# A change to a kernel

A Trainium2 kernel in Tile. Each change is traced through the code before it is run; then its result is given, and at the end why.

## The inputs

From the reference program:

~~~python
D_MODEL = 1024
BATCH = 1
SEQ = 256
DEPTH = 1
DEC_BATCH = 1
DEC_SEQ = 1024
PAST_LEN = 128
BRANCH_WIDTH = D_MODEL // 2
N_BRANCH = 4
SSD_HEAD_DIM = 64
SSD_HEADS = BRANCH_WIDTH // SSD_HEAD_DIM
SSD_GROUPS = 2
SSD_STATE = 64
SSD_CONV = 5
SSD_CHUNK = 128
SSD_CONV_CH = BRANCH_WIDTH + 2 * SSD_GROUPS * SSD_STATE
POOL_WINDOWS = (2, 4, 8, 16)
POOL_GROUPS = 4
POOL_GROUP_DIM = BRANCH_WIDTH // POOL_GROUPS
SGU_CHUNK = 128
SGU_GROUPS = 4
SGU_GROUP_DIM = BRANCH_WIDTH // SGU_GROUPS
GLA_HEADS = 4
GLA_KEY_DIM = 64
GLA_VAL_DIM = BRANCH_WIDTH // GLA_HEADS
GLA_GATE_RANK = 16
GLA_GATE_NORMALIZER = 16.0
GLA_CHUNK = 64
D_FF = 4 * D_MODEL
RMS_EPS = 1e-6
COL_SIZES = (BRANCH_WIDTH, SSD_CONV_CH, 2 * SSD_HEADS,
             BRANCH_WIDTH,
             BRANCH_WIDTH, BRANCH_WIDTH,
             GLA_HEADS * GLA_KEY_DIM, GLA_HEADS * GLA_KEY_DIM,
             BRANCH_WIDTH, BRANCH_WIDTH, 2 * GLA_GATE_RANK,
             N_BRANCH * D_MODEL)
~~~

The reference program's inputs, by name, type and shape:

~~~text
x_prompt: float32 [1, 256, 1024]
x_sample: float32 [1, 1024, 1024]
norm_mix_pre: float32 [1, 1024]
w_in: float32 [1, 1024, 8496]
ssd_conv_w: float32 [1, 5, 768]
ssd_conv_b: float32 [1, 768]
ssd_a_log: float32 [1, 2, 8]
ssd_dt_bias: float32 [1, 2, 8]
ssd_d: float32 [1, 8]
ssd_norm: float32 [1, 512]
pool_w: float32 [1, 4, 128, 128]
pool_scale: float32 [1, 512]
sgu_norm: float32 [1, 512]
sgu_w: float32 [1, 4, 128, 128]
sgu_b: float32 [1, 4, 128]
gla_gate_w2: float32 [1, 2, 16, 256]
gla_gate_b: float32 [1, 2, 256]
gla_norm: float32 [1, 512]
w_branch: float32 [1, 4, 512, 1024]
w_out: float32 [1, 1024, 1024]
norm_mix_post: float32 [1, 1024]
norm_ffn_pre: float32 [1, 1024]
w_ff1: float32 [1, 1024, 4096]
w_ff2: float32 [1, 4096, 1024]
norm_ffn_post: float32 [1, 1024]
~~~

## The kernel

This version passes the check below.

~~~python
from contextlib import ExitStack
import numpy as np
import concourse.bass as bass
import concourse.tile as tile
from concourse import mybir
from concourse._compat import with_exitstack
F32 = mybir.dt.float32
F32R = mybir.dt.float32r
U32 = mybir.dt.uint32
AF = mybir.ActivationFunctionType
ALU = mybir.AluOpType
AX = mybir.AxisListType
D = 1024
NTOK = 1280
NT = 10
CH = ((0, 256), (256, 512), (768, 512))
CT = ((0, 2), (2, 4), (6, 4))
SEQS = ((0, 2), (2, 10))
EPS = 1e-6
DFF = 4096
TCKW = dict()
EARLY = (0,)
ORDER = (0, 2, 1, 3)
GK_FILL = 4
SSD_FILL = (5, 5, 14)
GLA_FILL = (1.5, 16, 2, 4, 2, 7)
SGU_FILL = (15, 2, 4)
SMALL = {}
_off = 0
for _n, _w in (("conv_w", 30), ("conv_b", 6), ("dt_bias", 16), ("a_log", 16), ("ssd_d", 8),
               ("pool_scale", 4), ("gla_b", 4), ("gla_norm", 4)):
    SMALL[_n] = (_off, _w)
    _off += _w
NSMALL = _off
ROWS = {}
_off = 0
for _n, _w in (("mix_pre", 1024), ("mix_post", 1024), ("ffn_pre", 1024), ("ffn_post", 1024),
               ("ssd_norm", 512), ("sgu_norm", 512), ("sgu_b", 512)):
    ROWS[_n] = (_off, _w)
    _off += _w
NROWS = _off
Z_U = 0
XBC_U = Z_U + 8
MISC_U = XBC_U + 12
Q_U = MISC_U + 2
K_U = Q_U + 4
V_U = K_U + 4
R_U = V_U + 8
SV_U = R_U + 8
SU_U = SV_U + 8
PL_U = SU_U + 8
GATE_U = PL_U + 8
BR_U = GATE_U + 64
OUT_U = BR_U + 32
FF1_U = OUT_U + 16
FF2_U = FF1_U + 64
NUNITS = FF2_U + 64
@with_exitstack
def encoder_kernel(ctx, tc, x, wu, small, rows, w2, sguw, poolw, consts, y):
    nc = tc.nc
    PS = bass.MemoryType.PSUM
    PE, ACT, DVE, POOL, SP = nc.tensor, nc.scalar, nc.vector, nc.gpsimd, nc.sync
    def pool(name, bufs=1, **kw):
        return tc.alloc_tile_pool(name=name, bufs=bufs, reuse_waits="tile", **kw)
    dram = ctx.enter_context(tc.tile_pool(name="dram", bufs=1, space=bass.MemoryType.DRAM))
    cp = pool("const")
    hp = pool("h8")
    wp = pool("w")
    pmm = pool("pmm", space=PS)
    pmx = pool("pmx", space=PS)
    def mm_ps():
        return pmm.tile([128, 512], F32, tag="mm", name="mm", bufs=4)
    def mx_ps():
        return pmx.tile([128, 512], F32, tag="mx", name="mx", bufs=4)
    cst = cp.tile([128, 4, 128], F32, name="cst")
    SP.dma_start(out=cst, in_=consts)
    ident, maskf, maskb, ones = (cst[:, i, :] for i in range(4))
    sm = cp.tile([128, NSMALL], F32, name="sm")
    SP.dma_start(out=sm, in_=small)
    mh = cp.tile([128, 16], F32, name="mh")
    POOL.memset(mh, -0.5)
    def smv(name):
        o, w = SMALL[name]
        return sm[:, o:o + w]
    def row(name):
        o, w = ROWS[name]
        return rows[0, o:o + w].partition_broadcast(128)
    def rstd_of(p, ss, n, count, eps, name):
        ms = p.tile([128, n], F32, tag=name + "ms", name=name + "ms", bufs=2)
        DVE.tensor_scalar(out=ms, in0=ss, scalar1=1.0 / count, scalar2=eps, op0=ALU.mult, op1=ALU.add)
        rs = p.tile([128, n], F32, tag=name + "rs", name=name + "rs", bufs=2)
        POOL.tensor_tensor(out=rs, in0=ms, in1=mh[:, 0:n], op=ALU.pow)
        return rs
    def wload(u, hi=None, lo=None):
        raw = wp.tile([128, 512], F32, tag="raw", name="raw", bufs=3)
        SP.dma_start(out=raw, in_=wu[u])
        if hi is None:
            hi = wp.tile([128, 512], F32R, tag="w", name="whi", bufs=16)
            lo = wp.tile([128, 512], F32R, tag="w", name="wlo", bufs=16)
        ACT.copy(out=hi, in_=raw)
        DVE.tensor_tensor(out=lo, in0=raw, in1=hi.bitcast(F32), op=ALU.subtract)
        return hi, lo
    class WA:
        def __init__(self, u0, nk):
            self.nk = nk
            self.u = [wload(u0 + i) for i in range(nk // 4)]
        def get(self, p, k):
            return self.u[k // 4][p][:, (k % 4) * 128:(k % 4 + 1) * 128]
    class WB:
        def __init__(self, u0, nk, places=None):
            self.nk = nk
            self.u = [wload(u0 + i, *(places[i] if places else ())) for i in range(nk)]
        def get(self, p, k):
            return self.u[k][p]
    PASSES = ((0, 0), (0, 1), (1, 0))
    def gemm_a(ps, w, act, c, n):
        j, last = 0, 3 * w.nk - 1
        for k in range(w.nk):
            for a, b in PASSES:
                PE.matmul(ps[:, :n], w.get(a, k), act.rhs(b, k, c), start=j == 0, stop=j == last)
                j += 1
    def gemm_b(ps, w, act, t):
        j, last = 0, 3 * w.nk - 1
        for k in range(w.nk):
            for a, b in PASSES:
                PE.matmul(ps, act.lhs(b, k, t), w.get(a, k), start=j == 0, stop=j == last)
                j += 1
    class Acts:
        def __init__(self, name, cs=(0, 1, 2)):
            self.name = name
            self.t = [[None] * 5, [None] * 5]
            self.add(cs)
        def add(self, cs):
            for c in cs:
                for p in range(2):
                    for g in range(1 if c == 0 else 2):
                        self.t[p][2 * c - 1 + g if c else 0] = hp.tile(
                            [128, 4, 512] if c else [128, 8, 256], F32R, tag="h8", name=f"{self.name}{p}{c}{g}", bufs=10)
        def rhs(self, p, k, c):
            if c == 0:
                return self.t[p][0][:, k, :]
            return self.t[p][2 * c - 1 + k // 4][:, k % 4, :]
        def lhs(self, p, k, t):
            c = 0 if t < 2 else 1 if t < 6 else 2
            o = (t - CT[c][0]) * 128
            return self.rhs(p, k, c)[:, o:o + 128]
        def put(self, p, g, t):
            c = 0 if t < 2 else 1 if t < 6 else 2
            o = (t - CT[c][0]) * 128
            if c == 0:
                return self.t[p][0][:, 4 * g:4 * g + 4, o:o + 128]
            return self.t[p][2 * c - 1 + g][:, :, o:o + 128]
    def transpose_in(act, src, t):
        for g in range(2):
            tp = mx_ps()
            for i in range(4):
                k = 4 * g + i
                PE.transpose(tp[:, i * 128:(i + 1) * 128], src[:, k, :], ident)
            tp3 = tp.rearrange("p (a b) -> p a b", a=4)
            ACT.copy(out=act.put(0, g, t), in_=tp3)
            DVE.tensor_tensor(out=act.put(1, g, t), in0=tp3, in1=act.put(0, g, t).bitcast(F32), op=ALU.subtract)
    brd = [[dram.tile([4, 128, NTOK], F32, name=f"br{n}{p}") for p in "hl"] for n in range(4)]
    def put_tile(n, t, bh, bl):
        for p, b in enumerate((bh, bl)):
            SP.dma_start(out=brd[n][p][:, :, t * 128:t * 128 + 128].rearrange("k p t -> p k t"),
                         in_=b.bitcast(F32).rearrange("p (k t) -> p k t", k=4))
    ev = pool("ev", side="right")
    hT = Acts("hT")
    p0 = pool("p0")
    g0 = p0.tile([128, D], F32, name="g0")
    SP.dma_start(out=g0, in_=row("mix_pre"))
    for t in range(NT):
        xt = p0.tile([128, D], F32, name="xt", bufs=3)
        SP.dma_start(out=xt, in_=x[t * 128:(t + 1) * 128, :])
        xn = p0.tile([128, D], F32, name="xn", bufs=2)
        ss = p0.tile([128, 1], F32, name="ss", bufs=2)
        ACT.activation(out=xn, in_=xt, func=AF.Square, accum_out=ss)
        rs = rstd_of(p0, ss, 1, D, EPS, "n0")
        DVE.scalar_tensor_tensor(out=xn, in0=xt, scalar=rs, in1=g0, op0=ALU.mult, op1=ALU.mult)
        transpose_in(hT, xn.rearrange("p (k b) -> p k b", k=8), t)
    p0.release()
    def halves(ps, w, n, mm):
        j, last = 0, 3 * w.nk - 1
        for k in range(w.nk):
            for a, b in PASSES:
                mm(ps, w, a, b, k, j == 0, j == last)
                j += 1
            if k % 2:
                yield 6 * n / 2400.0
    def stream_a(w, evac):
        for c, (c0, n) in enumerate(CH):
            ps = mm_ps()
            yield from halves(ps, w, n, lambda ps, w, a, b, k, st, sp: PE.matmul(
                ps[:, :n], w.get(a, k), hT.rhs(b, k, c), start=st, stop=sp))
            evac(ps, c, c0, n)
    def stream_b(w, evac):
        for t in range(NT):
            ps = mm_ps()
            yield from halves(ps, w, 512, lambda ps, w, a, b, k, st, sp: PE.matmul(
                ps, hT.lhs(b, k, t), w.get(a, k), start=st, stop=sp))
            evac(ps, t)
    def scratch(name, n):
        return [dram.tile([128, 512], F32, name=f"{name}{i}") for i in range(n)]
    zd, svd = (scratch(nm, NT) for nm in ("zd", "svd"))
    vd, rd = (dram.tile([NT, 128, 512], F32, name=nm) for nm in ("vd", "rd"))
    qd, kd = ([dram.tile([128, NTOK], F32, name=f"{nm}{i}") for i in range(2)] for nm in "qk")
    sud, pld = (dram.tile([4, 128, NTOK], F32, name=nm) for nm in ("sud", "pld"))
    gtd = [[scratch(f"gtd{n}{d}", 3) for d in range(8)] for n in EARLY]
    def ev1(name):
        return ev.tile([128, 512], F32, tag="e1", name=name, bufs=3)
    def scaled(ps, n, mul):
        e = ev1("se")
        ACT.mul(out=e[:, :n], in_=ps[:, :n], mul=mul)
        return e
    def silu2(ps, n):
        th = ev1("th")
        ACT.activation(out=th[:, :n], in_=ps[:, :n], func=AF.Tanh, scale=0.5)
        DVE.scalar_tensor_tensor(out=th[:, :n], in0=th[:, :n], scalar=1.0, in1=ps[:, :n], op0=ALU.add, op1=ALU.mult)
        return th
    def gelu2(ps, n):
        a = ev1("ga")
        ACT.activation(out=a[:, :n], in_=ps[:, :n], func=AF.Square, scale=float(np.sqrt(0.044715)))
        DVE.scalar_tensor_tensor(out=a[:, :n], in0=a[:, :n], scalar=1.0, in1=ps[:, :n], op0=ALU.add, op1=ALU.mult)
        ACT.activation(out=a[:, :n], in_=a[:, :n], func=AF.Tanh, scale=float(np.sqrt(2.0 / np.pi)))
        DVE.scalar_tensor_tensor(out=a[:, :n], in0=a[:, :n], scalar=1.0, in1=ps[:, :n], op0=ALU.add, op1=ALU.mult)
        return a
    def tanh_half(ps, n):
        th = ev1("gt")
        ACT.activation(out=th[:, :n], in_=ps[:, :n], func=AF.Tanh, scale=0.5)
        return th
    tasks = []
    for dst, u0, mul in ((qd, Q_U, 0.125), (kd, K_U, 1.0)):
        for i in range(2):
            tasks.append((stream_a, WA, u0 + 2 * i, lambda ps, c, c0, n, d=dst[i], mul=mul: ACT.dma_start(
                out=d[:, c0:c0 + n], in_=scaled(ps, n, mul)[:, :n])))
    tasks.append((stream_b, WB, V_U, lambda ps, t: ACT.dma_start(out=vd[t], in_=scaled(ps, 512, 1.0))))
    tasks.append((stream_b, WB, R_U, lambda ps, t: SP.dma_start(out=rd[t], in_=silu2(ps, 512))))
    tasks.append((stream_b, WB, SV_U, lambda ps, t: SP.dma_start(out=svd[t], in_=gelu2(ps, 512))))
    for dsts, u0, f in ((sud, SU_U, gelu2), (pld, PL_U, lambda ps, n: scaled(ps, n, 1.0))):
        for g in range(4):
            tasks.append((stream_a, WA, u0 + 2 * g, lambda ps, c, c0, n, d=dsts[g], f=f: SP.dma_start(
                out=d[:, c0:c0 + n], in_=f(ps, n)[:, :n])))
    for i, n_b in enumerate(EARLY):
        for q in range(8):
            tasks.append((stream_a, WA, GATE_U + 16 * n_b + 2 * q, lambda ps, c, c0, n, d=gtd[i][q]: ACT.dma_start(
                out=d[c][:, :n], in_=tanh_half(ps, n)[:, :n])))
    def stream():
        w = tasks[0][1](tasks[0][2], 8)
        for i, (kind, load, u0, evac) in enumerate(tasks):
            nw = None
            for q, cost in enumerate(kind(w, evac)):
                if q == 3 and i + 1 < len(tasks):
                    nw = tasks[i + 1][1](tasks[i + 1][2], 8)
                yield cost
            w = nw
    pieces = stream()
    def fill(us):
        while us > 0:
            cost = next(pieces, None)
            if cost is None:
                return
            us -= cost
    w = WB(Z_U, 8)
    for t in range(NT):
        ps = mm_ps()
        gemm_b(ps, w, hT, t)
        SP.dma_start(out=zd[t], in_=silu2(ps, 512))
    order = ctx.enter_context(ExitStack())
    order.enter_context(tc.manual_schedule(engines={mybir.EngineType.PE}))
    sk = pool("sk")
    bc_cm = [sk.tile([128, NTOK + 4], F32, name=f"bccm{i}") for i in range(2)]
    b_tm = sk.tile([128, NT, 128], F32, name="b_tm")
    stb = sk.tile([128, NT, 256], F32, name="stb")
    cwh = sk.tile([128, 36], F32, name="cwh")
    ACT.mul(out=cwh, in_=sm[:, 0:36], mul=0.5)
    sv = pool("sv")
    def conv_gemm(i):
        w = WA(XBC_U + 2 * i, 8)
        pad = sv.tile([128, NTOK + 8], F32, name="pad", bufs=2)
        for a, b in ((0, 2), (258, 262), (1286, 1288)):
            POOL.memset(pad[:, a:b], 0.0)
        for c, (c0, n) in enumerate(CH):
            ps = mm_ps()
            gemm_a(ps, w, hT, c, n)
            o = 2 + c0 if c == 0 else 6 + c0
            ACT.copy(out=pad[:, o:o + n], in_=ps[:, :n])
        return pad
    w = WA(MISC_U, 8)
    misc = sv.tile([64, NTOK], F32, name="misc")
    for c, (c0, n) in enumerate(CH):
        ps = mm_ps()
        gemm_a(ps, w, hT, c, n)
        ACT.copy(out=misc[:, c0:c0 + n], in_=ps[0:64, :n])
    def s4(name):
        return sk.tile([128, 2, NT, 8], F32, name=name)
    def flat(a):
        return a.rearrange("p d t h -> p (d t h)")
    tp = mx_ps()
    for t in range(NT):
        PE.transpose(tp[:, t * 16:(t + 1) * 16], misc[32:48, t * 128:(t + 1) * 128], ident[32:48, 32:48])
    dtx, dt, dtt, dtu = s4("dtx"), s4("dt"), s4("dtt"), s4("dtu")
    for d in range(2):
        DVE.tensor_tensor(out=dtx[:, d], in0=tp[:, :160].rearrange("p (t e h) -> p e t h", t=NT, e=2)[:, d],
                          in1=smv("dt_bias")[:, 8 * d:8 * d + 8].unsqueeze(1).to_broadcast([128, NT, 8]), op=ALU.add)
    fx, fd, ft, fu = flat(dtx), flat(dt), flat(dtt), flat(dtu)
    ACT.activation(out=ft, in_=fx, func=AF.Abs)
    ACT.activation(out=ft, in_=ft, func=AF.Exp, scale=-1.0)
    DVE.tensor_scalar(out=fu, in0=ft, scalar1=1.0, scalar2=None, op0=ALU.add)
    ACT.activation(out=fd, in_=fu, func=AF.Ln)
    DVE.scalar_tensor_tensor(out=fd, in0=fx, scalar=0.0, in1=fd, op0=ALU.max, op1=ALU.add)
    DVE.scalar_tensor_tensor(out=ft, in0=fu, scalar=-1.0, in1=ft, op0=ALU.add, op1=ALU.subtract)
    DVE.reciprocal(out=fu, in_=fu)
    DVE.tensor_tensor(out=ft, in0=ft, in1=fu, op=ALU.mult)
    DVE.tensor_tensor(out=fd, in0=fd, in1=ft, op=ALU.subtract)
    ea = sk.tile([128, 16], F32, name="ea")
    ACT.activation(out=ea, in_=smv("a_log"), func=AF.Exp)
    for d in range(2):
        DVE.scalar_tensor_tensor(out=dtx[:, d], in0=dt[:, d], scalar=-1.0,
                                 in1=ea[:, 8 * d:8 * d + 8].unsqueeze(1).to_broadcast([128, NT, 8]),
                                 op0=ALU.mult, op1=ALU.mult)
    pad_b = conv_gemm(4)
    ps = mx_ps()
    PE.matmul(ps[:, 0:80], maskf, fx[:, 0:80], start=True, stop=True)
    PE.matmul(ps[:, 80:160], maskb, fx[:, 80:160], start=True, stop=True)
    PE.matmul(ps[:, 160:320], ones, fx, start=True, stop=True)
    acs, sdt, eacs = s4("acs"), dtt, dtu
    fa = flat(acs)
    ACT.copy(out=fa, in_=ps[:, 0:160])
    DVE.tensor_tensor(out=flat(sdt), in0=ps[:, 160:320], in1=fa, op=ALU.subtract)
    ACT.activation(out=flat(sdt), in_=flat(sdt), func=AF.Exp)
    DVE.tensor_tensor(out=flat(sdt), in0=flat(sdt), in1=fd, op=ALU.mult)
    ACT.activation(out=flat(eacs), in_=fa, func=AF.Exp)
    dec = sk.tile([128, 2, NT, 4], F32, name="dec")
    for g in range(2):
        ACT.activation(out=dec[64 * g:64 * g + 64].rearrange("p d t h -> p (d t) h"),
                       in_=ps[64 * g:64 * g + 64, 160:320].rearrange("p (q h) -> p q h", h=8)[:, :, 4 * g:4 * g + 4],
                       func=AF.Exp)
    acsd = [dram.tile([NT, 1024], F32, name=f"acsd{d}") for d in range(2)]
    pad_c = conv_gemm(5)
    for d in range(2):
        tp = mx_ps()
        PE.transpose(tp[0:80, 0:128], fa[:, 80 * d:80 * d + 80], ident)
        at = sk.tile([80, 128], F32, name="at", bufs=2)
        ACT.copy(out=at, in_=tp[0:80, 0:128])
        SP.dma_start(out=acsd[d].rearrange("t (h b) -> (t h) b", h=8), in_=at)
    def v8(a):
        return a.rearrange("p (h q) -> p h q", h=8)
    def bc8(a, n=64):
        return a.unsqueeze(2).to_broadcast([128, a.shape[1], n])
    def padt(t):
        return t * 128 if t < 2 else t * 128 + 4
    L = NTOK + 4
    xcm = [None] * 4
    for i in (4, 5, 0, 1, 2, 3):
        pad = pad_b if i == 4 else pad_c if i == 5 else conv_gemm(i)
        acc = bc_cm[i - 4] if i >= 4 else sv.tile([128, L], F32, name="xcm", bufs=4)
        DVE.tensor_scalar(out=acc, in0=pad[:, 0:L], scalar1=cwh[:, 5 * i:5 * i + 1], scalar2=cwh[:, 30 + i:31 + i],
                          op0=ALU.mult, op1=ALU.add)
        for k in range(1, 5):
            DVE.scalar_tensor_tensor(out=acc, in0=pad[:, k:k + L], scalar=cwh[:, 5 * i + k:5 * i + k + 1], in1=acc,
                                     op0=ALU.mult, op1=ALU.add)
        ACT.activation(out=pad[:, 0:L], in_=acc, func=AF.Tanh)
        DVE.scalar_tensor_tensor(out=acc, in0=pad[:, 0:L], scalar=1.0, in1=acc, op0=ALU.add, op1=ALU.mult)
        if i < 4:
            xcm[i] = acc
        elif i == 5:
            fill(4)
            for c, (t0, n) in enumerate(CT):
                tp = mx_ps()
                for q in range(n):
                    PE.transpose(tp[:, q * 128:(q + 1) * 128], bc_cm[0][:, padt(t0 + q):padt(t0 + q) + 128], ident)
                ACT.copy(out=b_tm[:, t0:t0 + n, :].rearrange("p a b -> p (a b)"), in_=tp[:, :n * 128])
    def chunk_state(ps, xs, d, t, p):
        sx = p.tile([128, 512], F32, name="sx", bufs=1)
        DVE.tensor_tensor(out=v8(sx), in0=v8(xs), in1=bc8(sdt[:, d, t, :]), op=ALU.mult)
        for g in range(2):
            PE.matmul(ps[64 * g:64 * g + 64, 0:256], b_tm[:, t, 64 * g:64 * g + 64], sx[:, 256 * g:256 * g + 256],
                      start=True, stop=True)
    def v2(a):
        return a.rearrange("p (g h) -> p g h", g=2)
    def v4(a):
        return a.rearrange("p (h q) -> p h q", h=4)
    xsd = scratch("xsd", NT)
    def token_major(t):
        tp = mx_ps()
        for i in range(4):
            PE.transpose(tp[:, i * 128:(i + 1) * 128], xcm[i][:, padt(t):padt(t) + 128], ident)
        xt = sv.tile([128, 512], F32, name="xst", bufs=2)
        ACT.copy(out=xt, in_=tp)
        ACT.dma_start(out=xsd[t], in_=xt)
        return xt
    def back_state(t, xt):
        if t not in (0, 2):
            ps = mx_ps()
            chunk_state(ps, xt, 1, t, sv)
            ACT.copy(out=stb[:, t], in_=ps[:, 0:256])
    fill(11)
    prev = None
    for t in list(range(NT - 1, -1, -1)):
        xt = token_major(t)
        fill(2)
        if prev:
            back_state(*prev)
        prev = t, xt
    back_state(*prev)
    for s0, s1 in SEQS:
        for a, b in zip(range(s1 - 1, s0 + 1, -1), range(s1 - 2, s0, -1)):
            tmp = sv.tile([128, 256], F32, name="rtmp", bufs=1)
            DVE.tensor_tensor(out=v4(tmp), in0=v4(stb[:, a]), in1=bc8(dec[:, 1, b, :]), op=ALU.mult)
            DVE.tensor_tensor(out=stb[:, b], in0=stb[:, b], in1=tmp, op=ALU.add)
    w2t = sv.tile([32, 512], F32, name="w2t")
    SP.dma_start(out=w2t, in_=w2)
    gkd = [dram.tile([128, NTOK], F32, name=f"gkd{h}") for h in range(4)]
    for hh in range(4):
        g1 = sv.tile([128, NTOK], F32, tag="pad", name="g1", bufs=2)
        g2 = sv.tile([128, NTOK], F32, tag="pad", name="g2", bufs=2)
        gb = smv("gla_b")[:, hh:hh + 1]
        for c, (c0, n) in enumerate(CH):
            ps = mx_ps()
            PE.matmul(ps[:, :n], w2t[:, 128 * hh:128 * hh + 128], misc[0:32, c0:c0 + n], start=True, stop=True)
            ACT.activation(out=g2[:, c0:c0 + n], in_=ps[:, :n], func=AF.Abs, bias=gb)
            DVE.tensor_scalar(out=g1[:, c0:c0 + n], in0=ps[:, :n], scalar1=gb, scalar2=0.0, op0=ALU.add, op1=ALU.min)
        fill(GK_FILL)
        ACT.activation(out=g2, in_=g2, func=AF.Exp, scale=-1.0)
        ACT.activation(out=g2, in_=g2, func=AF.Ln, bias=1.0)
        DVE.tensor_tensor(out=g1, in0=g1, in1=g2, op=ALU.subtract)
        SP.dma_start(out=gkd[hh], in_=g1)
    sv.release()
    sp = pool("sp")
    gnb = sp.tile([128, 512], F32, name="gnb")
    SP.dma_start(out=gnb, in_=row("ssd_norm"))
    ssd = {}
    rf = [None]
    def ssd_a(t):
        p0t = padt(t)
        xs = sp.tile([128, 512], F32, name="xs", bufs=2)
        SP.dma_start(out=xs, in_=xsd[t])
        E = []
        for d in range(2):
            e = sp.tile([128, 1024], F32, name="E", bufs=4)
            SP.dma_start(out=e, in_=acsd[d][t].partition_broadcast(128))
            E.append(e)
        zt = sp.tile([128, 512], F32, name="zt", bufs=2)
        SP.dma_start(out=zt, in_=zd[t])
        cb = sp.tile([128, 2, 128], F32, name="cb", bufs=2)
        for g in range(2):
            r = slice(64 * g, 64 * g + 64)
            ps = mx_ps()
            PE.matmul(ps[:, 0:128], bc_cm[0][r, p0t:p0t + 128], bc_cm[1][r, p0t:p0t + 128], start=True, stop=True)
            ACT.copy(out=cb[:, g, :], in_=ps[:, 0:128])
        for d in range(2):
            for h in range(8):
                eh = E[d][:, 128 * h:128 * h + 128]
                ACT.activation(out=eh, in_=eh, func=AF.Relu, scale=-1.0, bias=acs[:, d, t, h:h + 1])
            ACT.activation(out=E[d], in_=E[d], func=AF.Exp, scale=-1.0)
            DVE.tensor_tensor(out=v8(E[d]), in0=v8(E[d]), in1=bc8(dt[:, d, t, :], 128), op=ALU.mult)
        DVE.copy_predicated(out=v8(E[0]), mask=maskb.bitcast(U32).unsqueeze(1).to_broadcast([128, 8, 128]), data=v8(E[1]))
        e4 = E[0].rearrange("p (g h b) -> p g h b", g=2, h=4)
        DVE.tensor_tensor(out=e4, in0=e4, in1=cb.unsqueeze(2).to_broadcast([128, 2, 4, 128]), op=ALU.mult)
        DVE.tensor_tensor(out=cb, in0=cb, in1=ident.unsqueeze(1).to_broadcast([128, 2, 128]), op=ALU.mult)
        dg = sp.tile([128, 2], F32, name="dg", bufs=2)
        DVE.tensor_reduce(out=dg, in_=cb, op=ALU.add, axis=AX.X)
        co = sp.tile([128, 8], F32, name="co", bufs=2)
        DVE.tensor_tensor(out=v2(co), in0=v2(dt[:, 0, t, :]), in1=dg.unsqueeze(2).to_broadcast([128, 2, 4]), op=ALU.mult)
        DVE.tensor_tensor(out=co, in0=co, in1=smv("ssd_d"), op=ALU.add)
        yt = sp.tile([128, 512], F32, name="yt", bufs=2)
        DVE.tensor_tensor(out=v8(yt), in0=v8(xs), in1=bc8(co), op=ALU.mult)
        ssd[t] = E[0], xs, zt, yt
    def ssd_b(t):
        s0, s1 = SEQS[0] if t < 2 else SEQS[1]
        p0t = padt(t)
        E, xs, zt, yt = ssd[t]
        yd = mx_ps()
        for h in range(8):
            PE.matmul(yd[:, 64 * h:64 * h + 64], E[:, 128 * h:128 * h + 128], xs[:, 64 * h:64 * h + 64],
                      start=True, stop=True)
        y2 = sp.tile([128, 512], F32, name="y2", bufs=1)
        DVE.tensor_tensor(out=yt, in0=yd, in1=yt, op=ALU.add)
        dirs = [d for d in range(2) if s0 <= t + 2 * d - 1 < s1]
        d0, nd = dirs[0], len(dirs)
        for g in range(2):
            r = slice(64 * g, 64 * g + 64)
            cols = slice(256 * g, 256 * g + 256)
            yo = mx_ps()
            for d in dirs:
                PE.matmul(yo[:, 256 * d:256 * d + 256], bc_cm[1][r, p0t:p0t + 128], rf[0][r] if d == 0 else stb[r, t + 1],
                          start=True, stop=True)
            v = [a[:, 256 * d0:256 * (d0 + nd)].rearrange("p (d h q) -> p d h q", d=nd, h=4) for a in (y2, yo)]
            DVE.tensor_tensor(out=v[0], in0=v[1], op=ALU.mult,
                              in1=eacs[:, d0:d0 + nd, t, 4 * g:4 * g + 4].unsqueeze(3).to_broadcast([128, nd, 4, 64]))
            for d in dirs:
                DVE.tensor_tensor(out=yt[:, cols], in0=yt[:, cols], in1=y2[:, 256 * d:256 * d + 256], op=ALU.add)
        if t < s1 - 1:
            ps = mx_ps()
            chunk_state(ps, xs, 0, t, sp)
            nf = sp.tile([128, 256], F32, name="rf", bufs=2)
            if t == s0:
                ACT.copy(out=nf, in_=ps[:, 0:256])
            else:
                DVE.tensor_tensor(out=v4(nf), in0=v4(rf[0]), in1=bc8(dec[:, 0, t, :]), op=ALU.mult)
                DVE.tensor_tensor(out=nf, in0=nf, in1=ps[:, 0:256], op=ALU.add)
            rf[0] = nf
        DVE.tensor_tensor(out=yt, in0=yt, in1=zt, op=ALU.mult)
        ss = sp.tile([128, 2], F32, name="ssy", bufs=2)
        for g in range(2):
            ACT.activation(out=y2[:, 256 * g:256 * g + 256], in_=yt[:, 256 * g:256 * g + 256], func=AF.Square,
                           accum_out=ss[:, g:g + 1])
        rs = rstd_of(sp, ss, 2, 256, 4 * EPS, "ny")
        for g in range(2):
            DVE.scalar_tensor_tensor(out=yt[:, 256 * g:256 * g + 256], in0=yt[:, 256 * g:256 * g + 256],
                                     scalar=rs[:, g:g + 1], in1=gnb[:, 256 * g:256 * g + 256], op0=ALU.mult, op1=ALU.mult)
    def ssd_c(t):
        yt = ssd.pop(t)[-1]
        tp = mx_ps()
        for i in range(4):
            PE.transpose(tp[:, 128 * i:128 * i + 128], yt[:, 128 * i:128 * i + 128], ident)
        bh = ev.tile([128, 512], F32R, tag="bo", name="bh", bufs=3)
        bl = ev.tile([128, 512], F32R, tag="bo", name="bl", bufs=3)
        ACT.copy(out=bh, in_=tp)
        DVE.tensor_tensor(out=bl, in0=tp, in1=bh.bitcast(F32), op=ALU.subtract)
        put_tile(0, t, bh, bl)
    for t in range(NT + 2):
        if t < NT:
            ssd_a(t)
        fill(SSD_FILL[0] if t else SSD_FILL[2])
        if 1 <= t <= NT:
            ssd_b(t - 1)
        fill(SSD_FILL[1])
        if t >= 2:
            ssd_c(t - 2)
    sp.release()
    sk.release()
    gp = pool("gp")
    gnh = gp.tile([128, 4], F32, name="gnh")
    ACT.mul(out=gnh, in_=smv("gla_norm"), mul=0.5)
    reset = gp.tile([128, NT, 128], F32, name="reset")
    POOL.memset(reset, 1.0)
    POOL.memset(reset[0:64, :, 0:1], 0.0)
    POOL.memset(reset[64:128, :, 127:128], 0.0)
    rsf = reset.rearrange("p a b -> p (a b)")
    def bcl(a, n):
        return a.unsqueeze(2).to_broadcast([a.shape[0], a.shape[1], n])
    dbl = gp.tile([128, 128], F32, name="dbl")
    DVE.tensor_scalar(out=dbl, in0=ident, scalar1=1.0, scalar2=None, op0=ALU.add)
    gla = {}
    def gla_a(hh):
        qt = gp.tile([128, NT, 128], F32, name="qt", bufs=2)
        kt = gp.tile([128, NT, 128], F32, name="kt", bufs=2)
        g1 = gp.tile([128, NT, 128], F32, name="g1", bufs=1)
        g2 = gp.tile([128, NT, 128], F32, name="g2", bufs=1)
        f1, f2 = (a.rearrange("p a b -> p (a b)") for a in (g1, g2))
        SP.dma_start(out=f1, in_=gkd[hh])
        for dst, src in ((qt, qd), (kt, kd)):
            for b in range(2):
                SP.dma_start(out=dst[64 * b:64 * b + 64].rearrange("p a b -> p (a b)"),
                             in_=src[hh // 2][64 * (hh % 2):64 * (hh % 2) + 64, :])
        DVE.tensor_tensor_scan(out=f2[0:64], data0=rsf[0:64], data1=f1[0:64], initial=0.0, op0=ALU.mult, op1=ALU.add)
        DVE.tensor_tensor_scan(out=f2[64:128, ::-1], data0=rsf[64:128, ::-1], data1=f1[64:128, ::-1], initial=0.0,
                               op0=ALU.mult, op1=ALU.add)
        mid = gp.tile([128, NT], F32, name="mid", bufs=2)
        lst = gp.tile([128, NT], F32, name="lst", bufs=2)
        for b, (m, l) in enumerate(((63, 127), (64, 0))):
            r = slice(64 * b, 64 * b + 64)
            DVE.tensor_copy(out=mid[r], in_=g2[r, :, m])
            DVE.tensor_copy(out=lst[r], in_=g2[r, :, l])
        DVE.tensor_tensor(out=g2, in0=g2, in1=bcl(mid, 128), op=ALU.subtract)
        elm = gp.tile([128, NT], F32, name="elm", bufs=2)
        DVE.tensor_tensor(out=elm, in0=lst, in1=mid, op=ALU.subtract)
        for a in (mid, lst, elm):
            ACT.activation(out=a, in_=a, func=AF.Exp, scale=1.0 / 16)
        ACT.activation(out=f1, in_=f2, func=AF.Exp, scale=1.0 / 16)
        ACT.activation(out=f2, in_=f2, func=AF.Exp, scale=-1.0 / 16)
        DVE.tensor_tensor(out=qt, in0=qt, in1=g1, op=ALU.mult)
        DVE.tensor_tensor(out=kt, in0=kt, in1=g2, op=ALU.mult)
        return qt, kt, mid, lst, elm
    def gla_b(hh, nxt):
        qt, kt, mid, lst, elm = nxt
        vt = gp.tile([128, NT, 128], F32, name="vt", bufs=2)
        SP.dma_start(out=vt, in_=vd[:, :, 128 * hh:128 * hh + 128].rearrange("t p c -> p t c"))
        sa = gp.tile([128, NT, 128], F32, name="sa", bufs=1)
        ktms = []
        for c, (t0, n) in enumerate(CT):
            tp = mx_ps()
            for i in range(n):
                PE.transpose(tp[:, 128 * i:128 * i + 128], kt[:, t0 + i, :], ident)
            ktm = gp.tile([128, 512], F32, name="ktm", bufs=2)
            ACT.copy(out=ktm[:, :128 * n], in_=tp[:, :128 * n])
            ktms.append(ktm)
            if c:
                gla_state(c - 1, ktms, vt, sa, elm)
            fill(GLA_FILL[0])
        gla_state(2, ktms, vt, sa, elm)
        for s0, s1 in SEQS:
            for d in range(2):
                r = slice(64 * d, 64 * d + 64)
                order = list(range(s0, s1)) if d == 0 else list(range(s1 - 1, s0 - 1, -1))
                for a, b in zip(order[:-2], order[1:-1]):
                    DVE.scalar_tensor_tensor(out=sa[r, b, :], in0=sa[r, a, :], scalar=lst[r, b:b + 1], in1=sa[r, b, :],
                                             op0=ALU.mult, op1=ALU.add)
        ri = gp.tile([128, NT, 128], F32, name="ri", bufs=1)
        for s0, s1 in SEQS:
            POOL.memset(ri[0:64, s0, :], 0.0)
            POOL.memset(ri[64:128, s1 - 1, :], 0.0)
            DVE.tensor_tensor(out=ri[0:64, s0 + 1:s1, :], in0=sa[0:64, s0:s1 - 1, :], in1=bcl(mid[0:64, s0 + 1:s1], 128), op=ALU.mult)
            DVE.tensor_tensor(out=ri[64:128, s0:s1 - 1, :], in0=sa[64:128, s0 + 1:s1, :], in1=bcl(mid[64:128, s0:s1 - 1], 128),
                              op=ALU.mult)
        gla[hh] = qt, kt, vt, ri
    def gla_state(c, ktms, vt, sa, elm):
        t0, n = CT[c]
        ps = mx_ps()
        for i in range(n):
            PE.matmul(ps[:, 128 * i:128 * i + 128], ktms[c][:, 128 * i:128 * i + 128], vt[:, t0 + i, :], start=True, stop=True)
        DVE.tensor_tensor(out=sa[:, t0:t0 + n, :], in0=ps[:, :128 * n].rearrange("p (a b) -> p a b", a=n),
                          in1=bcl(elm[:, t0:t0 + n], 128), op=ALU.mult)
    def gla_att(hh, c):
        qt, kt = gla[hh][:2]
        t0, n = CT[c]
        m = 128 * n
        aps = []
        for d in range(2):
            ps = mx_ps()
            r = slice(64 * d, 64 * d + 64)
            for i in range(n):
                PE.matmul(ps[:, 128 * i:128 * i + 128], kt[r, t0 + i, :], qt[r, t0 + i, :], start=True, stop=True)
            aps.append(ps[:, :m].rearrange("p (a b) -> p a b", a=n))
        att = gp.tile([128, 4, 128], F32, name="att", bufs=2)[:, :n]
        ACT.copy(out=att, in_=aps[0])
        DVE.copy_predicated(out=att, mask=maskb.bitcast(U32).unsqueeze(1).to_broadcast([128, n, 128]), data=aps[1])
        DVE.tensor_tensor(out=att, in0=att, in1=dbl.unsqueeze(1).to_broadcast([128, n, 128]), op=ALU.mult)
        return att
    def gla_out(hh, c, att):
        qt, kt, vt, ri = gla[hh]
        t0, n = CT[c]
        rt = gp.tile([128, 4, 128], F32, name="rt", bufs=2)
        SP.dma_start(out=rt[:, :n], in_=rd[t0:t0 + n, :, 128 * hh:128 * hh + 128].rearrange("t p c -> p t c"))
        ps = mx_ps()
        for i in range(n):
            o = ps[:, 128 * i:128 * i + 128]
            PE.matmul(o, att[:, i, :], vt[:, t0 + i, :], start=True, stop=False)
            PE.matmul(o, qt[:, t0 + i, :], ri[:, t0 + i, :], start=False, stop=True)
        ss = gp.tile([128, 4], F32, name="sso", bufs=2)
        o1 = gp.tile([128, 4, 128], F32, name="o1", bufs=2)
        for i in range(n):
            ACT.activation(out=o1[:, i, :], in_=ps[:, 128 * i:128 * i + 128], func=AF.Square, accum_out=ss[:, i:i + 1])
        rs = rstd_of(gp, ss[:, :n], n, 128, EPS, f"no{n}")
        for i in range(n):
            DVE.scalar_tensor_tensor(out=o1[:, i, :], in0=ps[:, 128 * i:128 * i + 128], scalar=rs[:, i:i + 1],
                                     in1=rt[:, i, :], op0=ALU.mult, op1=ALU.mult)
        return o1
    def gla_store(hh, c, o1):
        t0, n = CT[c]
        m = 128 * n
        tp = mx_ps()
        for i in range(n):
            PE.transpose(tp[:, 128 * i:128 * i + 128], o1[:, i, :], ident)
        bh = ev.tile([128, 512], F32R, tag="bo", name="bh", bufs=3)
        bl = ev.tile([128, 512], F32R, tag="bo", name="bl", bufs=3)
        ACT.activation(out=bh[:, :m], in_=tp[:, :m], func=AF.Copy, scale=gnh[:, hh:hh + 1])
        DVE.scalar_tensor_tensor(out=bl[:, :m], in0=tp[:, :m], scalar=gnh[:, hh:hh + 1], in1=bh[:, :m].bitcast(F32),
                                 op0=ALU.mult, op1=ALU.subtract)
        for p, b in enumerate((bh, bl)):
            SP.dma_start(out=brd[3][p][hh, :, 128 * t0:128 * t0 + m], in_=b[:, :m].bitcast(F32))
    nxt = gla_a(0)
    fill(GLA_FILL[1])
    for hh in range(4):
        gla_b(hh, nxt)
        if hh < 3:
            nxt = gla_a(hh + 1)
        outs = []
        att = gla_att(hh, 0)
        fill(GLA_FILL[2] if hh else GLA_FILL[5])
        for c in range(3):
            a2 = gla_att(hh, c + 1) if c < 2 else None
            outs.append(gla_out(hh, c, att))
            att = a2
            fill(GLA_FILL[3])
            if c:
                gla_store(hh, c - 1, outs[c - 1])
        fill(GLA_FILL[4])
        gla_store(hh, 2, outs[2])
    gp.release()
    up = pool("up", side="right")
    wst = up.tile([128, 4, 128], F32, name="wst")
    SP.dma_start(out=wst, in_=sguw)
    snb = up.tile([128, 512], F32, name="snb")
    SP.dma_start(out=snb, in_=row("sgu_norm"))
    sbb = up.tile([128, 512], F32, name="sbb")
    SP.dma_start(out=sbb, in_=row("sgu_b"))
    pw = up.tile([128, 4, 128], F32, name="pw")
    SP.dma_start(out=pw, in_=poolw)
    PL = NTOK + 32
    def branch_out(n_b, k, c0, n, src, scale):
        bh = ev.tile([128, 512], F32R, tag="bo", name="bh", bufs=3)
        bl = ev.tile([128, 512], F32R, tag="bo", name="bl", bufs=3)
        ACT.activation(out=bh[:, :n], in_=src, func=AF.Copy, scale=scale)
        DVE.scalar_tensor_tensor(out=bl[:, :n], in0=src, scalar=scale, in1=bh[:, :n].bitcast(F32),
                                 op0=ALU.mult, op1=ALU.subtract)
        for p, b in enumerate((bh, bl)):
            SP.dma_start(out=brd[n_b][p][k, :, c0:c0 + n], in_=b[:, :n].bitcast(F32))
    def sgu_norm(t):
        a = up.tile([128, 512], F32, name="va", bufs=2)
        SP.dma_start(out=a, in_=svd[t])
        jk = up.tile([128, 512], F32, name="jk", bufs=3)
        ss = up.tile([128, 1], F32, name="ssv", bufs=2)
        ACT.activation(out=jk, in_=a, func=AF.Square, accum_out=ss)
        rs = rstd_of(up, ss, 1, 512, 4 * EPS, "nv")
        DVE.scalar_tensor_tensor(out=jk, in0=a, scalar=rs, in1=snb, op0=ALU.mult, op1=ALU.mult)
        return jk
    def sgu_mix(t, jk):
        ps = mx_ps()
        for g in range(4):
            PE.matmul(ps[:, 128 * g:128 * g + 128], jk[:, 128 * g:128 * g + 128], wst[:, g, :], start=True, stop=True)
        mt = up.tile([128, 512], F32, name="mt", bufs=2)
        DVE.tensor_tensor(out=mt, in0=ps, in1=sbb, op=ALU.add)
        a = up.tile([128, 512], F32, name="ua", bufs=2)
        SP.dma_start(out=a.rearrange("p (g b) -> p g b", g=4), in_=sud[:, :, 128 * t:128 * t + 128].rearrange("g p b -> p g b"))
        DVE.tensor_tensor(out=mt, in0=mt, in1=a, op=ALU.mult)
        bh = ev.tile([128, 512], F32R, tag="bo", name="bh", bufs=3)
        bl = ev.tile([128, 512], F32R, tag="bo", name="bl", bufs=3)
        ACT.activation(out=bh, in_=mt, func=AF.Copy, scale=0.5)
        DVE.scalar_tensor_tensor(out=bl, in0=mt, scalar=0.5, in1=bh.bitcast(F32), op0=ALU.mult, op1=ALU.subtract)
        put_tile(2, t, bh, bl)
    def pool_sums(g):
        win = 2 << g
        half = win // 2
        pad = up.tile([128, PL], F32, name="ppad", bufs=2)
        for a, b in ((0, 8), (264, 280), (1304, 1312)):
            POOL.memset(pad[:, a:b], 0.0)
        for o, c0, n in ((8, 0, 256), (280, 256, 1024)):
            SP.dma_start(out=pad[:, o:o + n], in_=pld[g][:, c0:c0 + n])
        s = up.tile([128, PL], F32, name="psum", bufs=2)
        src, ln, step = pad, PL, 1
        while step < win:
            ln -= step
            DVE.tensor_tensor(out=s[:, :ln], in0=src[:, :ln], in1=src[:, step:step + ln], op=ALU.add)
            src, step = s, 2 * step
        for a0, n in ((8, 256), (280, 1024)):
            for pos in list(range(half)) + list(range(n - half + 1, n)):
                cnt = min(pos + half - 1, n - 1) - max(pos - half, 0) + 1
                j = a0 + pos - half
                DVE.tensor_scalar(out=s[:, j:j + 1], in0=s[:, j:j + 1], scalar1=float(win) / cnt, scalar2=None, op0=ALU.mult)
            DVE.scalar_tensor_tensor(out=pad[:, a0:a0 + n], in0=s[:, a0 - half:a0 - half + n], scalar=1.0 / win,
                                     in1=pad[:, a0:a0 + n], op0=ALU.mult, op1=ALU.subtract)
        return pad
    def pool_mix(g, pad):
        for c, (c0, n) in enumerate(CH):
            o = 8 + c0 if c == 0 else 24 + c0
            ps = mx_ps()
            PE.matmul(ps[:, :n], pw[:, g, :], pad[:, o:o + n], start=True, stop=True)
            branch_out(1, g, c0, n, ps[:, :n], smv("pool_scale")[:, g:g + 1])
    pads = [pool_sums(0), None, None, None]
    jks = [sgu_norm(0), sgu_norm(1)]
    pads[1] = pool_sums(1)
    fill(SGU_FILL[0])
    for t in range(NT):
        if t + 2 < NT:
            jks.append(sgu_norm(t + 2))
        sgu_mix(t, jks[t])
        fill(SGU_FILL[1])
        if t in (1, 3, 5, 7):
            g = t // 2
            pool_mix(g, pads[g])
            if g < 2:
                pads[g + 2] = pool_sums(g + 2)
            fill(SGU_FILL[2])
    up.release()
    gt = pool("gt")
    def gate_tile(d, c, n):
        if d % 2:
            return gt.tile([128, n], F32, name=f"gth{n}", bufs=1 if c == 0 else 3)
        return wp.tile([128, 512], F32, tag="w", name="gth", bufs=16)
    spare = [gate_tile(1, c, n) for c, (c0, n) in enumerate(CH)]
    def gate(n_b, d):
        if n_b not in EARLY:
            w = WA(GATE_U + 16 * n_b + 2 * d, 8)
        ths = []
        for c, (c0, n) in enumerate(CH):
            th = spare.pop(0) if d % 2 and spare else gate_tile(d, c, n)
            if n_b in EARLY:
                SP.dma_start(out=th[:, :n], in_=gtd[EARLY.index(n_b)][d][c][:, :n])
            else:
                ps = mm_ps()
                gemm_a(ps, w, hT, c, n)
                ACT.activation(out=th[:, :n], in_=ps[:, :n], func=AF.Tanh, scale=0.5)
            ths.append(th)
        return ths
    for j, n_b in enumerate(ORDER):
        br = [[gt.tile([128, NTOK], F32R, name=f"bt{p}{k}") for k in range(4)] for p in range(2)]
        for k in range(4):
            for p in range(2):
                SP.dma_start(out=br[p][k].bitcast(F32), in_=brd[n_b][p][k])
        if j == 0:
            fill(1e9)
            order.close()
            ev.release()
            mp = pool("mp", side="right")
            merged = mp.tile([128, 8, NTOK], F32, name="merged")
        nxt = gate(n_b, 0)
        class BrAct:
            def rhs(self, p, k, c):
                return br[p][k][:, CH[c][0]:CH[c][0] + CH[c][1]]
        for d in range(8):
            ths = nxt
            wb = WA(BR_U + 8 * n_b + d, 4)
            if d < 7:
                nxt = gate(n_b, d + 1)
            for c, (c0, n) in enumerate(CH):
                ps = mm_ps()
                gemm_a(ps, wb, BrAct(), c, n)
                dst = merged[:, d, c0:c0 + n]
                th = ths[c][:, :n]
                if j == 0:
                    DVE.scalar_tensor_tensor(out=dst, in0=th, scalar=1.0, in1=ps[:, :n], op0=ALU.add, op1=ALU.mult)
                else:
                    DVE.scalar_tensor_tensor(out=th, in0=th, scalar=1.0, in1=ps[:, :n], op0=ALU.add, op1=ALU.mult)
                    DVE.tensor_tensor(out=dst, in0=dst, in1=th, op=ALU.add)
    gt.release()
    q0 = pool("q0")
    op = pool("op")
    wt = [hp.tile([128, 4, 512], F32R, tag="h8", name=f"wout{i}", bufs=10) for i in range(4)]
    h2T = Acts("h2T", (0, 1))
    x2d = [dram.tile([128, D], F32, name=f"x2d{t}") for t in range(NT)]
    gpost = op.tile([128, D], F32, name="gpost")
    SP.dma_start(out=gpost, in_=row("mix_post"))
    gpre = op.tile([128, D], F32, name="gpre")
    SP.dma_start(out=gpre, in_=row("ffn_pre"))
    order = ctx.enter_context(ExitStack())
    order.enter_context(tc.manual_schedule(engines={mybir.EngineType.PE}))
    def split(t):
        sh = op.tile([128, 8, 128], F32R, name="sh", bufs=2)
        sl = op.tile([128, 8, 128], F32R, name="sl", bufs=2)
        m = merged[:, :, 128 * t:128 * t + 128]
        ACT.mul(out=sh, in_=m, mul=0.5)
        DVE.scalar_tensor_tensor(out=sl, in0=m, scalar=0.5, in1=sh.bitcast(F32), op0=ALU.mult, op1=ALU.subtract)
        class SpAct:
            def lhs(self, p, k, t):
                return (sh, sl)[p][:, k, :]
        return SpAct()
    def k4(a):
        return a.rearrange("p (k b) -> p k b", b=128)
    def residual(t, ps):
        xt = op.tile([128, D], F32, name="oxt", bufs=2)
        SP.dma_start(out=xt, in_=x[t * 128:(t + 1) * 128, :])
        ht = merged[:, :, 128 * t:128 * t + 128]
        ss = op.tile([128, 3], F32, name="oss", bufs=2)
        for i in range(2):
            hh = ht[:, 4 * i:4 * i + 4, :]
            ACT.activation(out=hh, in_=k4(ps[i]), func=AF.Square, accum_out=ss[:, i:i + 1])
            DVE.tensor_tensor(out=hh, in0=k4(ps[i]), in1=k4(gpost[:, 512 * i:512 * i + 512]), op=ALU.mult)
        DVE.tensor_tensor(out=ss[:, 2:3], in0=ss[:, 0:1], in1=ss[:, 1:2], op=ALU.add)
        rs = rstd_of(op, ss[:, 2:3], 1, D, EPS, "op")
        DVE.scalar_tensor_tensor(out=k4(xt), in0=ht, scalar=rs, in1=k4(xt), op0=ALU.mult, op1=ALU.add)
        SP.dma_start(out=x2d[t], in_=xt)
        s2 = op.tile([128, 1], F32, name="os2", bufs=2)
        ACT.activation(out=ht, in_=k4(xt), func=AF.Square, accum_out=s2)
        rs = rstd_of(op, s2, 1, D, EPS, "oq")
        DVE.scalar_tensor_tensor(out=ht, in0=k4(xt), scalar=rs, in1=k4(gpre), op0=ALU.mult, op1=ALU.mult)
        return ht
    w = [WB(OUT_U, 8), WB(OUT_U + 8, 8, [(wt[k // 4][:, k % 4, :], wt[2 + k // 4][:, k % 4, :]) for k in range(8)])]
    act = split(0)
    pend = []
    for t in range(NT):
        nact = split(t + 1) if t + 1 < NT else None
        ps = [mm_ps(), mm_ps()]
        for half in range(2):
            gemm_b(ps[half], w[half], act, t)
        act = nact
        pend.append(residual(t, ps))
        if 1 <= t <= CT[2][0]:
            transpose_in(h2T, pend[t - 1], t - 1)
    hid, fin = {}, {}
    h2T.add((2,))
    def ffn1(f):
        w = WA(FF1_U + 2 * f, 8)
        hq, nb = (qp, 2) if f % 3 else (q0, 1)
        hh = hq.tile([128, NTOK], F32R, name="hidh", bufs=nb)
        hl = hq.tile([128, NTOK], F32R, name="hidl", bufs=nb)
        for c, (c0, n) in enumerate(CH):
            if f == 0:
                for t in ((6, 7), (8,), (9,))[c]:
                    transpose_in(h2T, pend[t], t)
            ps = mm_ps()
            gemm_a(ps, w, h2T, c, n)
            r = q0.tile([128, 512], F32, name="relu", bufs=2)
            ACT.activation(out=r[:, :n], in_=ps[:, :n], func=AF.Relu)
            ACT.activation(out=r[:, :n], in_=r[:, :n], func=AF.Square)
            ACT.copy(out=hh[:, c0:c0 + n], in_=r[:, :n])
            DVE.tensor_tensor(out=hl[:, c0:c0 + n], in0=r[:, :n], in1=hh[:, c0:c0 + n].bitcast(F32), op=ALU.subtract)
        hid[f] = (hh, hl)
    ffn1(0)
    order.close()
    op.release()
    mp.release()
    qp = pool("qp", side="right")
    fp = pool("fp")
    acc = [fp.tile([128, D], F32, name=f"acc{t}") for t in range(NT)]
    gfin = fp.tile([128, D], F32, name="gfin")
    SP.dma_start(out=gfin, in_=row("ffn_post"))
    def ffn2(fs, first, last):
        ws = [[wload(FF2_U + 2 * f + e) for e in range(2)] for f in fs]
        for t in range(NT):
            for e in range(2):
                ps = mm_ps()
                j, end = 0, 3 * len(fs) - 1
                for i, f in enumerate(fs):
                    for a, p in PASSES:
                        PE.matmul(ps, hid[f][p][:, 128 * t:128 * t + 128], ws[i][e][a], start=j == 0, stop=j == end)
                        j += 1
                dst = acc[t][:, 512 * e:512 * e + 512]
                if first:
                    ACT.copy(out=dst, in_=ps)
                else:
                    DVE.tensor_tensor(out=dst, in0=dst, in1=ps, op=ALU.add)
                if last:
                    if e == 0:
                        xt = fp.tile([128, D], F32, name="fx", bufs=2)
                        SP.dma_start(out=xt, in_=x2d[t])
                        fin[t] = xt, fp.tile([128, 2], F32, name="fss", bufs=2)
                    ACT.activation(out=mx_ps(), in_=dst, func=AF.Square, accum_out=fin[t][1][:, e:e + 1])
            if last and t:
                finish(t - 1)
        if last:
            finish(NT - 1)
    def finish(t):
        xt = fin[t][0]
        ss = fin[t][1]
        s1 = fp.tile([128, 1], F32, name="fs1", bufs=2)
        DVE.tensor_tensor(out=s1, in0=ss[:, 0:1], in1=ss[:, 1:2], op=ALU.add)
        rs = rstd_of(fp, s1, 1, D, EPS, "fn")
        for e in range(2):
            cols = slice(512 * e, 512 * e + 512)
            a = acc[t][:, cols]
            DVE.tensor_tensor(out=a, in0=a, in1=gfin[:, cols], op=ALU.mult)
        for e in range(2):
            cols = slice(512 * e, 512 * e + 512)
            a = acc[t][:, cols]
            DVE.scalar_tensor_tensor(out=a, in0=a, scalar=rs, in1=xt[:, cols], op0=ALU.mult, op1=ALU.add)
            SP.dma_start(out=y[t * 128:(t + 1) * 128, cols], in_=a)
    NF = DFF // 128
    blocks = [(0,)] + [(f, f + 1) for f in range(1, NF - 3, 2)] + [(NF - 3, NF - 2, NF - 1)]
    nxt = 1
    for b, fs in enumerate(blocks):
        while nxt < min(NF, fs[0] + 3):
            ffn1(nxt)
            nxt += 1
        ffn2(fs, b == 0, b == len(blocks) - 1)
    fp.release()
    qp.release()
    q0.release()
    for p in (pmx, pmm, wp, hp, cp):
        p.release()
def _unit_a(w, cols):
    k = w.shape[0] // 512
    return w[:, cols].reshape(k, 4, 128, 128).transpose(0, 2, 1, 3).reshape(k, 128, 512)
def _unit_b(w, c0):
    return w[:, c0:c0 + 512].reshape(-1, 128, 512)
def _layout(inp):
    w_in = inp["w_in"][0]
    u = []
    def a(w, c0, n):
        for i in range(n):
            u.append(_unit_a(w, slice(c0 + 128 * i, c0 + 128 * i + 128)))
    u.append(_unit_b(w_in, 0))
    a(w_in, 512, 6)
    u.append(_unit_a(w_in, np.r_[4368:4400, 1280:1296, 1280:1360]))
    a(w_in, 2832, 2)
    a(w_in, 3088, 2)
    u.append(_unit_b(w_in, 3344))
    u.append(_unit_b(w_in, 3856))
    u.append(_unit_b(w_in, 2320))
    a(w_in, 1808, 4)
    a(w_in, 1296, 4)
    a(w_in, 4400, 32)
    for n in range(4):
        a(inp["w_branch"][0, n], 0, 8)
    for e in range(2):
        u.append(_unit_b(inp["w_out"][0], 512 * e))
    a(inp["w_ff1"][0], 0, 32)
    ff2 = inp["w_ff2"][0].reshape(32, 128, 2, 512).transpose(0, 2, 1, 3).reshape(64, 128, 512)
    u.append(ff2)
    wu = np.concatenate(u, 0)
    assert wu.shape[0] == NUNITS, wu.shape
    def cols(v):
        return v.reshape(-1, 128).T
    def bc(v):
        return np.broadcast_to(v.reshape(1, -1), (128, v.size))
    gb = inp["gla_gate_b"][0].reshape(2, 4, 64)
    small = np.concatenate([
        inp["ssd_conv_w"][0].reshape(5, 6, 128).transpose(2, 1, 0).reshape(128, 30),
        cols(inp["ssd_conv_b"][0]),
        bc(inp["ssd_dt_bias"][0]), bc(inp["ssd_a_log"][0]), bc(inp["ssd_d"][0]),
        cols(inp["pool_scale"][0]),
        gb.transpose(0, 2, 1).reshape(128, 4),
        cols(inp["gla_norm"][0]),
    ], 1)
    rows = np.concatenate([inp[k][0].reshape(-1) for k in (
        "norm_mix_pre", "norm_mix_post", "norm_ffn_pre", "norm_ffn_post", "ssd_norm", "sgu_norm", "sgu_b")])[None]
    g2 = inp["gla_gate_w2"][0].reshape(2, 16, 4, 64)
    w2 = np.zeros((2, 16, 4, 2, 64), g2.dtype)
    for d in range(2):
        w2[d, :, :, d, :] = g2[d]
    i = np.arange(128)
    consts = np.stack([np.eye(128), i[:, None] <= i[None], i[:, None] >= i[None], np.ones((128, 128))], 1).astype(np.float32)
    return {
        "x": np.concatenate([inp["x_prompt"][0], inp["x_sample"][0]], 0),
        "wu": wu,
        "small": small,
        "rows": rows,
        "w2": w2.reshape(32, 512),
        "sguw": inp["sgu_w"][0].transpose(2, 0, 1),
        "poolw": inp["pool_w"][0].transpose(1, 0, 2),
        "consts": consts,
    }
def kernel(**inputs):
    import concourse.bacc as _bacc
    from concourse.bass_utils import run_bass_kernel_spmd as _run
    nc = _bacc.Bacc("TRN2", target_bir_lowering=False, num_devices=1)
    arrays, args = {}, []
    for name, a in _layout({k: np.asarray(v) for k, v in inputs.items()}).items():
        a = np.ascontiguousarray(a)
        arrays[f"in_{name}_dram"] = a
        args.append(nc.dram_tensor(f"in_{name}_dram", a.shape, mybir.dt.from_np(a.dtype), kind="ExternalInput").ap())
    args.append(nc.dram_tensor("out_0_dram", (NTOK, D), F32, kind="ExternalOutput").ap())
    with tile.TileContext(nc, **TCKW) as tc:
        encoder_kernel(tc, *args)
    r = _run(nc, [arrays], core_ids=[0])
    got = r.results[0]["out_0_dram"]
    return got[None, :256], got[None, 256:]
~~~

## The check

Each version is built for the chip and then run in the instruction-level simulator with its race detector on. The run must end, and the outputs must be finite and agree with the reference within bounds. A version can fail by a data race, a semaphore race, a deadlock, NaN or inf, wrong values, a read of memory that it has not written, or a refusal by the build. The simulator fills memory that was never written with NaN and refuses most reads of bytes that still belong to an earlier tile. Tile gives a tile its slot at its first write; tiles of one tag take their slots in the order in which the code first writes them, while other ready work may be reordered; a deadlock over slots is found when the kernel is built.

## Change 1, to the kernel above

~~~diff
--- before.py
+++ after.py
@@ -228,18 +228,19 @@
         th = ev1("gt")
         ACT.activation(out=th[:, :n], in_=ps[:, :n], func=AF.Tanh, scale=0.5)
         return th
-    tasks = []
+    tasks = [(stream_b, WB, R_U, lambda ps, t: SP.dma_start(out=rd[t], in_=silu2(ps, 512)))]
     for dst, u0, mul in ((qd, Q_U, 0.125), (kd, K_U, 1.0)):
         for i in range(2):
             tasks.append((stream_a, WA, u0 + 2 * i, lambda ps, c, c0, n, d=dst[i], mul=mul: ACT.dma_start(
                 out=d[:, c0:c0 + n], in_=scaled(ps, n, mul)[:, :n])))
     tasks.append((stream_b, WB, V_U, lambda ps, t: ACT.dma_start(out=vd[t], in_=scaled(ps, 512, 1.0))))
-    tasks.append((stream_b, WB, R_U, lambda ps, t: SP.dma_start(out=rd[t], in_=silu2(ps, 512))))
+    for g in range(4):
+        tasks.append((stream_a, WA, PL_U + 2 * g, lambda ps, c, c0, n, d=pld[g]: ACT.dma_start(
+            out=d[:, c0:c0 + n], in_=scaled(ps, n, 1.0)[:, :n])))
     tasks.append((stream_b, WB, SV_U, lambda ps, t: SP.dma_start(out=svd[t], in_=gelu2(ps, 512))))
-    for dsts, u0, f in ((sud, SU_U, gelu2), (pld, PL_U, lambda ps, n: scaled(ps, n, 1.0))):
-        for g in range(4):
-            tasks.append((stream_a, WA, u0 + 2 * g, lambda ps, c, c0, n, d=dsts[g], f=f: SP.dma_start(
-                out=d[:, c0:c0 + n], in_=f(ps, n)[:, :n])))
+    for g in range(4):
+        tasks.append((stream_a, WA, SU_U + 2 * g, lambda ps, c, c0, n, d=sud[g]: SP.dma_start(
+            out=d[:, c0:c0 + n], in_=gelu2(ps, n)[:, :n])))
     for i, n_b in enumerate(EARLY):
         for q in range(8):
             tasks.append((stream_a, WA, GATE_U + 16 * n_b + 2 * q, lambda ps, c, c0, n, d=gtd[i][q]: ACT.dma_start(
~~~

### Trace

1. The diff, in order.
 - `tasks = []` becomes a list that starts with the R task: `stream_b`, `WB`, `R_U`, which writes `rd[t]` through `silu2` and an SP DMA. It uses tags `w`, `raw`, `mm` and `e1`.
 - The four q/k tasks and V keep their bodies and now follow R.
 - The old R task after V goes. Four PL tasks take its place, and their DMAs into `pld[g]` move from SP to ACT.
 - SV keeps its body.
 - The joint SU/PL loop becomes an SU-only loop on SP into `sud[g]`.
 - The gate tasks stay last. New order: R, q0, q1, k0, k1, V, PL×4, SV, SU×4, gates×8.

2. Closure bindings in the new loops. `d=pld[g]` and `d=sud[g]` are default arguments, so each lambda keeps its own destination. `scaled(ps, n, 1.0)[:, :n]` is an SBUF F32 source of n columns into `d[:, c0:c0 + n]` with the same n, so shapes match. A plain F32 store from the ACT queue is an HWDGE DMA, which the Trainium skill's page on DMA allows (issue plain transfers from SP or ACT). Nothing is cast. This closes.

3. Are all destinations still filled before their readers appear in the code? `halves` yields `6 * n / 2400.0`: 1.28 for n=512 and 0.64 for n=256. A `stream_b` task is 10·4 = 40 pieces. A `stream_a` task is 12 pieces (4 of 0.64, 8 of 1.28). Piece ranges: R 0–39, q/k 40–87, V 88–127, PL 128–175, SV 176–215, SU 216–263, gates 264–359.
 - `fill(4)` takes 4 pieces, `fill(11)` 9, and ten `fill(2)` take 20, giving 33.
 - Four `fill(GK_FILL)` reach 37, 41, 46 and 50.
 - The SSD loop starts with `fill(14)` to 63 and `fill(5)` to 69. It is at 91 after the first fill of t=3, 127 after t=7, and 166 after t=11.

4. `gla_a(0)` reads `qd` and `kd` at 166. Their last evacuation ran when piece 88 was requested, so they are written. V's last evacuation ran at piece 128, before `gla_b` reads `vd`. R's ran at piece 40, long before `gla_out` reads `rd`.

5. The GLA phase: `fill(16)` reaches 180. Head 0 ends at 206, head 1 at 230, head 2 at 257. In head 3, three `fill(1.5)` reach 263 and the next `fill(2)` reaches 266. SU's last evacuation therefore runs before `up` opens. `svd`, `sud` and `pld` are all complete in code before `sgu_norm(0)`, `sgu_mix(0)` and `pool_sums(0)`. No read of unwritten DRAM comes from the reordering.

6. The slots of the weights. `wload` allocates `whi` and `wlo` with `tag="w", bufs=16`. `WA(u, 8)` makes `nk // 4` = 2 units, thus 4 tiles. `WB(u, 8)` makes 8 units, thus 16 tiles, the whole tag. The first task was a `WA`; it is now a `WB`. Where is it loaded? `w = tasks[0][1](tasks[0][2], 8)` runs at the first `next(pieces)`, which is `fill(4)` in the branch `elif i == 5` of the conv loop.

7. State just before that `fill(4)`. Z, MISC and the weights of `conv_gemm(4)` and `conv_gemm(5)` have all their matmuls earlier in the PE order, so their slots can come free. R's 16 tiles can then all be written, and they occupy all 16 slots.

8. How long are they held? `stream_b` uses `w.get(a, k)` for every k at every t from 0 to 9. Every hi tile is read by the passes with a=0 and every lo tile by a=1, so none of the 16 tiles has its last reader before t=9. The matmuls of t=9 are pieces 36 to 39. By step 3, `fill(4)` emits only pieces 0–3 (t=0). Pieces 36–39 come in the first and second `fill(GK_FILL)`.

9. What asks for a `w` slot in between? At `q == 3`, still inside `fill(4)`, the stream loads q0's `WA` with 4 tiles. Then the loop `for i in (4, 5, 0, 1, 2, 3)` goes on to i=0, and `conv_gemm(0)` executes `w = WA(XBC_U + 2 * i, 8)`: 4 more tiles. Tiles of one tag are first written in code order, so conv 0's tiles come behind R's 16 and q0's 4. Both sets need slots that R's tiles hold.

10. Could the PE run R's remaining tiles first and free the slots? The region is under `tc.manual_schedule(engines={mybir.EngineType.PE})`, entered before `sk = pool("sk")`, and closed only at `order.close()` after `fill(1e9)`. The PE keeps the code's order. The matmuls of `conv_gemm(0)` (`gemm_a(ps, w, hT, c, n)`) stand after R piece 3 and before R piece 4, which belongs to `fill(11)` after the conv loop.

11. The chain: conv 0's matmuls need their weights; `ACT.copy(out=hi, in_=raw)` of those weights needs a `w` slot; a slot is freed only by R's matmuls at t=9; those stand behind conv 0's matmuls on the PE. That is a cycle. Reordering on ACT, DVE or SP does not touch it, since both ends are fixed by the tag order and the PE order.

12. Does the same count close for the code before the change? There `fill(4)` loaded q0 and, at `q == 3`, q1: 8 tiles. Eight slots remain for the conv weights, 4 at a time, each freed by its own earlier matmuls. Its `WB` loads came later: V's was requested at the fourth piece of k1 (piece 39), in the gk fills after the last `conv_gemm`. Nothing outside the stream takes a `w` tile from there until the gates. The hazard is therefore new, and comes from a 16-tile load placed ahead of `conv_gemm(0..3)`.

13. Remaining tags: `e1` has 3 slots and each evacuation uses one, released by its DMA. `mm` has 4 banks and each piece group uses one; after piece 3 the group for t=0 is fully accumulated, and its evacuation is emitted at the next request. While `conv_gemm(0)` runs, one bank is held by R's t=0 group, and three remain. No second cycle appears there.

14. Weighing: data order, closures and DMA issuers hold. The slot cycle on tag `w` does not depend on timing; it holds on every schedule with the PE in code order. The forecast is a deadlock over slots, to be met when the kernel is built, before any value is computed.

Verdict before the run: it deadlocks (chance of passing: 3 in 100).

### Result

The version deadlocked.

~~~text
DeadlockException: Deadlock detected!
Tile whi_1172 (needed by I-1174, InstTensorCopy from kernel.py::100) is waiting for a slot of tag 'w' of pool 'w' (bufs=16); all of that tag's slots are held by whi_1099, whi_1105, whi_1111, whi_1117, whi_1123, whi_1129, whi_1135, whi_1141, wlo_1100, wlo_1106, wlo_1112, wlo_1118, wlo_1124, wlo_1130, wlo_1136, wlo_1142.
Tile raw_1204 (needed by I-1205, InstDMACopy from kernel.py::96) is waiting for a slot of tag 'raw' (without tag= or offset=, a tile's tag is its name) of pool 'w' (bufs=3); all of that tag's slots are held by raw_1170, raw_1176, raw_1198.
Tile pad_1414 (needed by I-1415, InstMemset from kernel.py::282) is waiting for a slot of tag 'pad' (without tag= or offset=, a tile's tag is its name) of pool 'sv' (bufs=2); all of that tag's slots are held by pad_1210, pad_1312.
If the tiles on a line above must be live at the same time, raise bufs= for their tag or give some of them another tag.
  line 1025, in kernel: with tile.TileContext(nc, **TCKW) as tc:
~~~

## Trying a fix

Steps 6 to 11 found this: the eight `whi` and eight `wlo` holders of tag `w` are R's 16 tiles, and `whi_1172` is the waiting tile of the next load, q0's first; the `raw` and `pad` lines pile up behind it. R's load must follow the last `conv_gemm`.

~~~diff
--- before.py
+++ after.py
@@ -366,5 +366,4 @@
             xcm[i] = acc
         elif i == 5:
-            fill(4)
             for c, (t0, n) in enumerate(CT):
                 tp = mx_ps()
@@ -396,4 +395,5 @@
             chunk_state(ps, xt, 1, t, sv)
             ACT.copy(out=stb[:, t], in_=ps[:, 0:256])
+    fill(4)
     fill(11)
     prev = None
~~~

The stream now starts after every conv weight load, so `conv_gemm(0)` to `conv_gemm(3)` never queue behind R's 16 tiles. From there only the stream takes tag `w` until the gates, and its own matmuls free the slots in PE order. R stays first, and 4 plus 9 pieces are issued before the back-state loop as before, so every later count stands. No space is added. The remaining risk is a cycle on another tag that the first message hid; none is visible. Chance of passing: 91 in 100.

The patched version passed the check.

The run confirms that the moved `fill(4)` cures the deadlock, and the check found no second fault; the patched version was not run on a chip. The task order of the change stays whole. Given up is the stream's PE work between conv 5's matmuls and the transposes of `bc_cm[0]`, which is conv 4's output; those four pieces now follow the last `conv_gemm`. The cause's "R's load must follow the last `conv_gemm`" is too strong: draining all 40 R pieces before conv 0's load would also free the slots.

## Why change 1 failed

The deciding rule is that Tile serves one tag in code order of first writes, while `manual_schedule` keeps the PE in code order; the first half is stated under the check, and the second is the kernel's own line. A slot comes free only after its tile's last use, here its last reader. Before the change, `fill(4)` issued six pieces and loaded two `WA` tasks, 8 of 16 tiles, which left eight slots for the loads of conv 0 to 3, 4 tiles each.

On a chip. The build stops while the instructions are being ordered, so no program exists and nothing reaches a chip.

The trace in hindsight. The forecast was right, by the right cause. Steps 8 to 11 decided it.

Step 12 is false in one place: V's load at piece 39 comes "in the gk fills after the last `conv_gemm`". Recounted for the earlier order, `fill(4)` ends at 6 pieces, `fill(11)` at 17 and the ten `fill(2)` at 41, so piece 39 falls in the tenth `fill(2)`. That is still after the last `conv_gemm`, so the argument stands.

Step 13 left out the tags `raw` and `pad`, which the message shows full. Both follow from the cycle on `w`: a `raw` tile is held until its copy into `whi` and its subtraction have run, and a `pad` tile of `conv_gemm` waits for matmuls whose weights never arrive. The patch leaves both tags at their sizes and passes. The patched version keeps the changed task order and the piece counts after `fill(11)`, and its pass supports steps 2 to 5.

To carry over. When a reordered work stream shares a weight tag with code between its fills, count the tiles each task loads at every fill. Each load, together with the loads ahead of it in the tag's order, must find enough slots that are free or held by tiles whose last readers stand before that load's own matmuls in the fixed PE order.
